# A change to a kernel

A Trainium2 kernel in raw Bass. Each change is traced through the code before it is run; then its result is given, and at the end why.

## The inputs

From the reference program:

~~~python
D_MODEL = 2048
BATCH = 1
SEQ = 256
DEPTH = 1
CTX_LEN = 256
GRID_W = 64
CHUNK = 128
EPS = 1e-6
ADA_CHUNKS = 6
R_HEADS = 8
R_DK = 64
R_DV = 128
R_QK = R_HEADS * R_DK
R_WIDTH = R_HEADS * R_DV
ROPE_BASE = 10000.0
M_HEADS = 4
M_DK = 128
M_DV = 256
M_QK = M_HEADS * M_DK
M_WIDTH = M_HEADS * M_DV
M_CONV = 3
M_N_GATES = 2 * 2 * M_HEADS
P_HEADS = 8
P_NKEYS = 128
P_EXPERTS = P_NKEYS * P_NKEYS
P_DQ = 256
P_TOPK = 16
P_BLOCK = 128
IN_SPLITS = (R_QK, R_QK, R_WIDTH, R_WIDTH, M_QK, M_QK, M_WIDTH, M_WIDTH, M_N_GATES, D_MODEL, D_MODEL)
IN_COLS = 2 * R_QK + 2 * R_WIDTH + 2 * M_QK + 2 * M_WIDTH + M_N_GATES + 2 * D_MODEL
N_MEM = 256
NEG = -1e30
POOL_WINDOWS = (2, 4, 8, 16)
POOL_GROUPS = 4
POOL_GW = D_MODEL // 8
POOL_W = POOL_GROUPS * POOL_GW
SWA_CONFIGS = ((128, 1), (512, 4), (2048, 16))
SWA_GROUPS = 3
SWA_HPG = 4
SWA_HEADS = SWA_GROUPS * SWA_HPG
HEAD_DIM = 128
SWA_QKV = SWA_HEADS * HEAD_DIM
SWA_OUT = SWA_HPG * HEAD_DIM
BLK = 128
GLA_HEADS = 4
def setup_inputs(seed=0):
    out = dict(first_inputs(seed))
    for name, value in second_inputs(seed + 1).items():
        if name != "x":
            out[name + "_2"] = value
    return out
def setup_inputs(seed=0):
    import zlib
    import numpy as np
    out = dict(_drawn_inputs(seed))
    spreads = {}
    factors = {}
    for name, (base, spread) in spreads.items():
        noise = np.random.default_rng([zlib.crc32(name.encode()), seed]).standard_normal(out[name].shape)
        drawn = base * np.exp(spread * noise) if base else spread * noise
        out[name] = jnp.asarray(drawn.astype(out[name].dtype))
    for name, factor in factors.items():
        out[name] = (out[name] * factor).astype(out[name].dtype)
    return out
~~~

## The kernel

This version passes the check below. Parts that the changes do not touch are left out, as marked.

~~~python
from contextlib import ExitStack
import numpy as np
import concourse.bass as bass
from concourse import mybir
F32 = mybir.dt.float32
F32R = mybir.dt.float32r
U32 = mybir.dt.uint32
ALU = mybir.AluOpType
ACT = mybir.ActivationFunctionType
AX = mybir.AxisListType.X
ds = bass.ds
P = 128
T = 256
TB = T // P
D = 2048
KB = D // P
CG = 512
EPS = 1e-6
SLOTS = 4
TILE_K = 4
R_HEADS, R_DK, R_DV = 8, 64, 128
# ... lines 22 to 28 left out
PEER_H, PEER_K, PEER_TOP = 8, 128, 16
HP = 2 * PEER_H
PICKS = PEER_H * PEER_TOP
# ... lines 32 to 44 left out
class Steps:
    def __init__(self, eng, sem):
        self.eng, self.sem, self.n, self.moved = eng, sem, 0, 0
    def __call__(self, ins):
        ins.then_inc(self.sem, 1)
        self.n += 1
        self.eng.wait_ge(self.sem, self.n + self.moved)
    def enter(self, i, per):
        self.first, self.per, self.moved = self.n, per, i * per
# ... lines 54 to 58 left out
    def sem(name):
        e.phase_sems.append(nc.alloc_semaphore(name=name))
        return e.phase_sems[-1]
# ... lines 62 to 146 left out
def phase_opening(nc, e):
    ring, ps, io = e.ring, e.ps, e.io
    with ExitStack() as ctx:
        sem = phase_semaphores(nc, e)
        sb = lambda name, shape, dt=F32: ctx.enter_context(nc.sbuf_tensor(name, shape, dt))
# ... lines 152 to 273 left out
        def _(act):
# ... lines 275 to 280 left out
            act.dma_start(e.ident[:], io["k_ident"]).then_inc(rows_in, 16)
# ... lines 282 to 291 left out
            for f in range(PAIRS):
                act.wait_ge(x_turned, f + 1)
                act.activation(e.hT[:, 2 * f:2 * f + 2].rearrange("p k t -> p (k t)"), ps[:, 4 + f % 2], ACT.Copy).then_inc(x_out, 1)
            act.wait_ge(ctx_turned_out, PAIRS)
            def modulate_x(k):
                if k not in summed_by_vector:
                    act.activation(x_sum(k), blocks(e.hT[:, k]), ACT.Identity, scale=e.scale1[:, k, 0:1], bias=e.ada[:, k, 0:1])
                else:
                    act.wait_ge(x_summed, summed_by_vector.index(k) + 1)
                act.activation(e.hT_hi[:, k], e.hT[:, k], ACT.Identity, scale=e.scale1[:, k, 0:1], bias=e.ada[:, k, 0:1]).then_inc(h_out, 1)
            def modulate_ctx(k):
                scale, shift = e.scale1[:, k, 1:2], e.ada[:, k, 1:2]
                act.activation(e.ch_sum[k], e.chT[:, k], ACT.Identity, scale=scale, bias=shift)
                act.activation(e.chT_hi[:, k], e.chT[:, k], ACT.Identity, scale=scale, bias=shift).then_inc(ctx_out, 1)
# ... lines 306 to 311 left out
            def columns(c):
                first, at_context = CHUNKS[c]
                if c == N - 1:
                    act.wait_ge(cond_done, ADA2 // SUM_GROUPS)
                    act.wait_ge(gates_kept, 1)
                if c == CONTEXT:
                    act.wait_ge(gates_done, 1)
                for j in range(width[c]):
                    if j < width[c] - 1:
                        act.wait_ge(tb_done, sum(width[:c]) - c + j + 1)
                    else:
                        act.wait_ge(split.free, split.free_after((c + 1) * SLOTS))
                    cols, at = (e.lat[:, j], first) if j < TB else (e.cxt[:, j - TB], at_context)
                    dst, src = cols[:, at:at + CG], out_bank(first_out[c] + j)
                    if first in (MV, MV + CG):
                        at += (first - MV) // M_DV
                        dst = cols[:, at:at + 2 * V_STRIDE].rearrange("p (h e) -> p h e", e=V_STRIDE)[:, :, 0:M_DV]
                        src = src.rearrange("p (h e) -> p h e", e=M_DV)
                    act.activation(dst, src, ACT.Copy).then_inc(cols_out, 1)
# ... lines 331 to 335 left out
                split.write_hi(act, ring, (m, base), m)
                modulate(m * TILE_K)
# ... lines 338 to 347 stand in the diff
            columns(N - 1)
        @block.gpsimd
# ... lines 350 to 364 left out
        def _(pe):
# ... lines 366 to 370 left out
            def dense_piece(m, h, j):
# ... lines 372 to 381 left out
                for kk in range(split.HALF):
                    k = t * TILE_K + h * split.HALF + kk
                    (hi, lo), w_hi, w_lo = lhs(k, j), split.hi[:, at, kk], split.lo[:, at, kk]
                    pe.matmul(out_bank(q), hi, w_hi, start=(k == 0), stop=False, skip_group_check=True)
                    pe.matmul(out_bank(q), hi, w_lo, start=False, stop=False, skip_group_check=True)
                    mm = pe.matmul(out_bank(q), lo, w_hi, start=False, stop=(k == KB - 1), skip_group_check=True)
# ... lines 388 to 402 left out
            def turn_x(f):
                for first, bank, kept, turned in ((0, 4, x_out, x_turned), (TB, 2, ctx_turned_out, ctx_turned)):
                    if f >= 2:
                        pe.wait_ge(kept, f - 1)
                    for kk in range(2):
                        for tb in range(TB):
                            tr = pe.transpose(ps[:, bank + f % 2, (kk * TB + tb) * P:(kk * TB + tb + 1) * P],
                                              normed[first + tb][:, (2 * f + kk) * P:(2 * f + kk + 1) * P], e.ident[:])
                    tr.then_inc(turned, 1)
            def turn_stage(s):
                pe.wait_ge(stage_out, s + 1)
                for i in range(TILE_K):
                    tr = pe.transpose(ps[:, 6 + s % 2, i * P:(i + 1) * P], stage_rows[:, s % 2, i * P:(i + 1) * P], e.ident[:])
                tr.then_inc(stage_turned, 1)
            def gate_columns():
                pe.wait_ge(gate_lo_ready, 1)
                for j, (hi, lo) in enumerate(((lambda k: e.hT_hi[:, k], lambda k: e.hT_lo[:, :, k]), (lambda k: e.chT_hi[:, k], lambda k: e.chT_lo[k]))):
                    for k in range(KB):
                        pe.matmul(ps[0:2 * N_GATES, 1, j * T:(j + 1) * T], w_gate_split[:, k].rearrange("p a n -> p (a n)"), hi(k),
                                  start=(k == 0), stop=(k == KB - 1), skip_group_check=True)
                        mm = pe.matmul(ps[0:N_GATES, 1, j * T:(j + 1) * T], w_gate_hi[:, k], lo(k), start=False, stop=(k == KB - 1), skip_group_check=True)
# ... lines 424 to 435 left out
            pe.transpose(ps[:, 6, 0:92], rows_b[:], e.ident[0:92, 0:92]).then_inc(rows_turned, 1)
            pe.transpose(ps[:, 7, 0:P], rows_a[:], e.ident[:]).then_inc(rows_turned, 1)
# ... lines 438 to 586 left out
class WeightSplit:
# ... lines 588 to 595 left out
    def write_hi(self, act, ring, piece, m, halves=(0, 1)):
        slot, turn = piece
        ring.arrived(act, slot, turn)
        for h in halves:
            act.wait_ge(self.free, m * 2 + (h + 1))
            act.activation(self.hi[:, self.place(slot, h)], ring.tile[:, slot, h * self.HALF:(h + 1) * self.HALF], ACT.Copy).then_inc(self.hi_ready, 1)
# ... lines 602 to 649 left out
def phase_first_block(nc, e):
    ring, ps, io, lat, cxt = e.ring, e.ps, e.io, e.lat, e.cxt
    with ExitStack() as ctx:
        sem = phase_semaphores(nc, e)
        sb = lambda name, shape, dt=F32: ctx.enter_context(nc.sbuf_tensor(name, shape, dt))
# ... lines 655 to 661 left out
        N_COLS, N_OUT = len(COLS), D // CG
# ... lines 663 to 670 left out
        GROUPS = N_COLS + 3 * N_OUT
# ... lines 672 to 734 left out
        LF_AT, SUM_AT = HEAD_AT[2], HEAD_AT[-1] + 1
        R_NORM = SUM_AT + 2
# ... lines 737 to 807 left out
        def _(pe):
# ... lines 809 to 928 left out
            def numerator(n):
# ... lines 930 to 935 left out
                for tb in range(TB):
                    blocks = [j for j in range(J) if j >= TB or j == tb or (j > tb) == (d == 1)]
                    for i, j in enumerate(blocks):
                        begin, end = i == 0, i == len(blocks) - 1
                        weight = ew[:, n % 2, j, tb * P:(tb + 1) * P]
# ... lines 941 to 952 left out
            def turn_merged(f):
# ... lines 954 to 956 left out
                for a in range(2):
                    for tb in range(TB):
                        tr = pe.transpose(ps[:, fill_bank(f), a * T + tb * P:a * T + (tb + 1) * P],
                                          gate_r(f // 2)[:, tb, (f % 2 * 2 + a) * P:(f % 2 * 2 + a + 1) * P], e.ident[:])
# ... lines 961 to 995 left out
        def _(act):
            def columns(g):
                act.wait_ge(split.free, split.free_after(M0 + tiles_at_end[g]))
                if g == 0:
                    act.wait_ge(kdec_ready, 2)
                if g == 1:
                    act.wait_ge(state_done, 1)
                for i in range(2):
                    if g == 7 + i:
                        act.wait_ge(normed, 2)
                if g == N_COLS - 1:
                    act.wait_ge(y_ready, 1)
                for tb in range(TB):
                    act.activation(cols_at[g][:, tb], ps[:, 2 * (g % 2) + tb], cols_fn[g]).then_inc(cols_out, 1)
# ... lines 1010 to 1015 left out
            def below_max(n):
# ... lines 1017 to 1021 left out
                for j in range(J):
                    x = act.activation(ew[:, n % 2, j], max_rows[:, r], ACT.Exp, scale=-1.0, bias=us[:, j, r:r + 1])
                x.then_inc(exp_ready, 1)
            def copy_hi(f, turned_sem, at, out_sem):
                act.wait_ge(turned_sem, f + 1)
                for a in range(2):
                    x = act.activation(at(2 * f + a), ps[:, fill_bank(f), a * T:(a + 1) * T].rearrange("p (b t) -> p b t", b=TB), ACT.Copy)
# ... lines 1029 to 1035 left out
            for m in range(SLOTS_ALL):
                if m + 1 < SLOTS_ALL:
                    split.write_hi(act, ring, ((m + 1) % SLOTS, base + (m + 1) // SLOTS), M0 + m + 1)
# ... lines 1039 to 1049 stand in the diff
                    if m == TURN_AT[f]:
                        act.wait_ge(turn_done, f + 1)
                        act.activation(turned[:, f].rearrange("p a t -> p (a t)"), ps[:, turn_bank[f]], ACT.Copy,
                                       scale=R_DK ** -0.5 if f in (2, 3) else 1.0).then_inc(turn_out, 1)
                if m == STATE_AT + 1:
                    act.wait_ge(state_done, 1)
                    act.activation(state, ps[:, V:V + 2].rearrange("p b (h e) -> p (b h) e", e=R_DV), ACT.Copy).then_inc(state_out, 1)
                for h in range(R_HEADS):
                    if m == OUT_AT[h]:
                        act.wait_ge(y_done, h + 1)
                        act.activation(ret_y[:, :, h * R_DV:(h + 1) * R_DV], ps[:, V + h % 2, 0:T].rearrange("p (b e) -> p b e", b=TB),
                                       ACT.Copy).then_inc(y_out, 1)
                for h in range(R_HEADS):
                    if m == HEAD_AT[h] - 1:
                        act.wait_ge(dlog_ready, h + 1)
# ... lines 1065 to 1073 stand in the diff
                        act.wait_ge(conv_ready, i + 1)
                        act.activation(convs[i][3], convs[i][3], ACT.Silu).then_inc(silu_out, 1)
                if m == SUM_AT + 2:
# ... lines 1077 to 1101 left out
            act.activation(ps[:, 6, 0:1], e.ident[:, 0:1], ACT.Sqrt)
        @block.vector
        def _(dve):
# ... lines 1105 to 1135 left out
            def weigh_ret(h):
                dve.wait_ge(dexp_ready, h + 1)
                for s in range(TB):
                    on = dti[:, h % 2, s, s * P:(s + 1) * P]
                    x = dve.tensor_tensor(on, on, e.ident[:], ALU.add)
# ... lines 1141 to 1375 left out
def phase_peer(nc, e):
    ring, ps, io, TOP = e.ring, e.ps, e.io, PEER_TOP
    with ExitStack() as ctx:
        sem = phase_semaphores(nc, e)
        sb = lambda name, shape, dt=F32: ctx.enter_context(nc.sbuf_tensor(name, shape, dt))
        base, N, NB = ring.turn, HP * PEER_K // CG, CG // P
        GROUPS, ROWS = TB * PICKS // 2, 4
        next_turn = base + N + 2 * MEM_W // CG
        PER_TB, PER_ROUTE = GROUPS // TB, TOP // 2
        ROUTES, R_PICKS = GROUPS // PER_ROUTE, TOP
# ... lines 1386 to 1389 left out
        PARTS, SPREAD_FROM = 4, 6
# ... lines 1391 to 1395 left out
        query_ends = lambda G: [u for u, part in query_parts(G) if part == PARTS - 1] if G >= 0 else []
        def lists_at(r):
            return 8 * r - 6 if r < PEER_H else 8 * PEER_H - 6 + 6 * (r - PEER_H)
        down, up = nc.alloc_sbuf_tensor_at("down_rows", [P, ROWS, D], F32, offset=e.split2_at), sb("up_rows", [P, ROWS, D])
        scores, acc = sb("key_scores", [P, HP, TB, PEER_K]), sb("expert_sum", [P, D])
# ... lines 1401 to 1414 left out
        expert, weight = sb("picked_experts", [P, TB * PICKS], U32), sb("picked_weights", [P, TB * PICKS])
        dots, share = (sb(f"pick_{n}", [P, TB * PICKS]) for n in ("dots", "share"))
        gelu = dots
# ... lines 1418 to 1427 left out
        THIRD_CHUNK, third_query = EARLY_CHUNK + 1, acc[:].rearrange("p (a n) -> p a n", a=TILE_K)
        gt2_row, GATE_ROW = spare_tile[0:1].rearrange("p a n -> p (a n)"), PER_TB - 8
        query_tile = lambda n, s: early_query[s] if n == EARLY_CHUNK else third_query if n == THIRD_CHUNK and s == 0 else ring.tile[:, s]
        diag_even, diag_odd = (lambda G: diag[:, 2 + G % 2]), (lambda G: diag[:, G % 2])
# ... lines 1432 to 1437 left out
        g_pre, xn = mem[0], (h2[:, 0], up[:, 0])
# ... lines 1439 to 1443 left out
        square_out = ps[:, 0:4].rearrange("p b n -> p (b n)")
        x1_ready, x1_squared = sem("x1_ready"), sem("x1_squared")
# ... lines 1446 to 1452 stand in the diff
        lists_read, shifted, exp_done = sem("lists_read"), sem("softmax_shifted"), sem("softmax_exp")
        picks_ready, weights_ready, go = sem("picks_ready"), sem("weights_ready"), sem("gather_go")
# ... lines 1455 to 1461 stand in the diff
        rows_in, xn_ready, xn_turned, hi_out, lo_out = sem("tail_rows_in"), sem("pre_xn_ready"), sem("pre_xn_turned"), sem("pre_hi_out"), sem("pre_lo_out")
        mem_in, mem_squares, mem_var, mem_root = sem("mem_in"), sem("mem_squares"), sem("mem_var"), sem("mem_root")
# ... lines 1464 to 1469 left out
        TAIL = PER_TB
# ... lines 1471 to 1478 left out
        XN = XF + 7
        ROW_AT = (XF - 2, XF + 3, XF + 5)
# ... lines 1481 to 1488 stand in the diff
            for s in (3, 1, 0, 2):
                if s == 1:
                    sp.wait_ge(e.split.free, e.split.free_after(e.split_tiles))
                if s == 0:
                    sp.dma_start(third_query, query_source(THIRD_CHUNK, 0)).then_inc(third_query_in, 16)
# ... lines 1494 to 1503 left out
            sp.wait_ge(dot_done, PICKS)
# ... lines 1505 to 1510 left out
            sp.wait_ge(dot_done, TB * PICKS)
# ... lines 1512 to 1527 left out
        def _(pool):
            for G in range(GROUPS):
# ... lines 1530 to 1535 left out
                for p in (2 * G, 2 * G + 1):
                    if p >= ROWS:
                        pool.wait_ge(dot_done, p - ROWS + 1)
                        pool.sem_inc(go, 1)
                    pool.indirect_dma_start(down[:, p % ROWS], None, io["peer_down"][0],
                                            bass.IndirectOffsetOnAxis(ap=expert[:, p:p + 1], axis=0)).then_inc(down_landed[p % ROWS], 16)
                if G == 0:
# ... lines 1543 to 1549 stand in the diff
            for f in range(FILLS_X - 1):
                pool.wait_ge(x2_ready, 1 + f + 1)
                pool.tensor_tensor(part(e.x[:, 1], f), part(acc[:], f), part(final_g, f), ALU.mult).then_inc(xf_ready, 1)
# ... lines 1553 to 1556 left out
        def _(pe):
            def query(u, parts):
# ... lines 1559 to 1561 left out
                for s in parts:
# ... lines 1563 to 1567 left out
                    elif nb == 0 and n == THIRD_CHUNK and s == 0:
                        pe.wait_ge(third_query_in, 16)
# ... lines 1570 to 1592 left out
            def turn_keys(n, f):
                if n >= 2:
                    pe.wait_ge(turned_out, n - 1)
                for a in range(4):
                    tr = pe.transpose(ps[:, 4 + n % 2, a * P:(a + 1) * P], keys(4 * f + a), e.ident[:])
                tr.then_inc(turned, 1)
            def turn_h2(n, tb, g):
# ... lines 1600 to 1602 left out
                for a in range(4):
                    tr = pe.transpose(ps[:, 4 + n % 2, a * P:(a + 1) * P], h2[:, tb, (4 * g + a) * P:(4 * g + a + 1) * P], e.ident[:])
                tr.then_inc(turned, 1)
            def turn_xn(tb, f):
# ... lines 1607 to 1610 left out
                for a in range(4):
                    tr = pe.transpose(ps[:, fill_bank(tb, f), a * P:(a + 1) * P], xn[tb][:, (4 * f + a) * P:(4 * f + a + 1) * P], e.ident[:])
                tr.then_inc(xn_turned, 1)
            def early_products(t):
                ring.arrived(pe, t, next_turn)
                for kk in range(TILE_K):
                    k = t * TILE_K + kk
                    mm = pe.matmul(ps[:, 0], e.hT[:, k, P:2 * P], ring.tile[:, t, kk], start=(k == 0), stop=False, skip_group_check=True)
                if t == EARLY - 1:
                    mm.then_inc(early_done, 1)
            def first_tile(t):
                split = e.split2
                pe.wait_ge(lo_out, FILLS_X + t + 1)
                for h in range(2):
# ... lines 1625 to 1629 left out
                    for kk in range(split.HALF):
                        k = t * TILE_K + h * split.HALF + kk
                        (hi, lo), w_hi, w_lo = e.h_split(k, 1), split.hi[:, at, kk], split.lo[:, at, kk]
                        pe.matmul(ps[:, 1], hi, w_hi, start=(k == 0), stop=False, skip_group_check=True)
                        pe.matmul(ps[:, 1], hi, w_lo, start=False, stop=False, skip_group_check=True)
                        mm = pe.matmul(ps[:, 1], lo, w_hi, start=False, stop=False, skip_group_check=True)
                    mm.then_inc(split.free, 1)
            def last_product(t, h, kk):
# ... lines 1638 to 1640 left out
                pe.matmul(e.last_bank(1), hi, w_hi, start=False, stop=False, skip_group_check=True)
                pe.matmul(e.last_bank(1), hi, w_lo, start=False, stop=False, skip_group_check=True)
                mm = pe.matmul(e.last_bank(1), lo, w_hi, start=False, stop=(k == KB - 1), skip_group_check=True)
# ... lines 1644 to 1667 left out
            for u in range(2, 4):
                score(u)
# ... lines 1670 to 1690 stand in the diff
                    mm.then_inc(odd_added, 1)
                for u in query_ends(G - 1):
# ... lines 1693 to 1695 left out
                if 0 <= G - MEM_TURN < KB // 2:
# ... lines 1697 to 1700 left out
                    for a in range(2):
                        for tb in range(TB):
                            tr = pe.transpose(ps[:, f % 2, (a * TB + tb) * P:(a * TB + tb + 1) * P], mem[tb][:, (2 * f + a) * P:(2 * f + a + 1) * P], e.ident[:])
                    tr.then_inc(mem_turned, 1)
                if 0 <= G - KV < KV_PIECES:
# ... lines 1706 to 1711 left out
                    for kk in range(KV_K):
                        k = t * KV_K + kk
                        for n in range(N_KV):
                            mm = pe.matmul(ps[:, 2 * n + tb], memT[:, k, tb * P:(tb + 1) * P], kv_tile(s)[:, kk, n], start=(k == 0), stop=(k == KB - 1),
                                           skip_group_check=True)
# ... lines 1717 to 1720 left out
                if G == GATE_ROW:
# ... lines 1722 to 1724 left out
                    for b in range(FILLS_X):
                        mm = pe.matmul(ps[:, b], e.ident[0:1, 0:1].to_broadcast([1, P]), part(gt2_row, b), start=True, stop=True)
                    mm.then_inc(gt2_row_spread, 1)
                for i in range(3):
                    if G == ROW_AT[i]:
# ... lines 1730 to 1734 left out
                        for b in range(FILLS_X):
                            mm = pe.matmul(ps[:, b], e.ident[32 * i:32 * i + 1, 32 * i:32 * i + 1].to_broadcast([1, P]), part(row(i), b), start=True, stop=True)
# ... lines 1737 to 1751 left out
        def _(act):
            step = e.act_step
            def copy_query(u):
# ... lines 1755 to 1762 left out
                act.activation(qT[:, u % 2, cols], ps[:, u % 2, cols], ACT.Copy).then_inc(q_out, 1)
            def copy_score(u):
                i, tbs = UNITS[u]
                act.wait_ge(s_done, u + 1)
                cols = slice(tbs[0] * P, (tbs[-1] + 1) * P)
                act.activation(scores[:, i].rearrange("p b k -> p (b k)")[:, cols], ps[:, 2 + u % 2, cols], ACT.Copy).then_inc(s_out, 1)
            def copy_keys(n, f):
                act.wait_ge(turned, n + 1)
                act.activation(keysT[:, 4 * f:4 * f + 4].rearrange("p a k -> p (a k)"), ps[:, 4 + n % 2], ACT.Copy).then_inc(turned_out, 1)
            def copy_h2(n, tb, g):
                act.wait_ge(turned, n + 1)
                act.activation(e.hT[:, 4 * g:4 * g + 4, tb * P:(tb + 1) * P], ps[:, 4 + n % 2].rearrange("p (a t) -> p a t", a=4),
                               ACT.Copy).then_inc(turned_out, 1)
            def softmax_exp(r):
                w = weight[:, r * R_PICKS:(r + 1) * R_PICKS]
                act.wait_ge(shifted, r + 1)
                act.activation(w, w, ACT.Exp).then_inc(exp_done, 1)
            def copy_hi(tb, f):
# ... lines 1781 to 1783 left out
                if tb == 0 and f < EARLY:
                    act.activation(e.hT[:, 4 * f:4 * f + 4, P:2 * P], turned_xn, ACT.Copy).then_inc(full_out, 1)
                act.activation(e.hT_hi[:, 4 * f:4 * f + 4, tb * P:(tb + 1) * P], turned_xn, ACT.Copy).then_inc(hi_out, 1)
# ... lines 1787 to 1805 left out
            for u in range(2, 4):
                copy_score(u)
# ... lines 1808 to 1837 stand in the diff
                        softmax_exp(r)
                if G == GATE_ROW + 1:
                    act.wait_ge(gt2_row_spread, 1)
                    act.activation(gt2_first, square_out, ACT.Copy).then_inc(gt2_first_in, 1)
# ... lines 1842 to 1844 left out
                for i in range(3):
                    if G == ROW_AT[i] + 1:
# ... lines 1847 to 1849 left out
                        act.activation(spread[i], square_out, ACT.Copy).then_inc(rows_out, 1)
# ... lines 1851 to 1869 left out
                if 0 <= G - MEM_SCALE < TB:
                    j = G - MEM_SCALE
                    act.wait_ge(mem_inverse, 1)
                    act.activation(mem[j], mem[j], ACT.Copy, scale=mem_rstd[:, j:j + 1]).then_inc(mem_normed, 1)
                if 0 <= G - (MEM_TURN + 1) < KB // 2:
                    f = G - (MEM_TURN + 1)
                    act.wait_ge(mem_turned, f + 1)
                    act.activation(memT[:, 2 * f], ps[:, f % 2, 0:T], ACT.Copy, scale=e.cols_b[:, 72 + 2 * f:73 + 2 * f])
                    act.activation(memT[:, 2 * f + 1], ps[:, f % 2, T:2 * T], ACT.Copy, scale=e.cols_b[:, 73 + 2 * f:74 + 2 * f]).then_inc(mem_turned_out, 1)
                if G == KV + KV_PIECES + 1:
                    act.wait_ge(kv_tb_done, 1)
                    act.wait_ge(ring.used, used_after((N + N_KV) * SLOTS, base))
                    for n in range(N_KV):
                        for tb in range(TB):
                            act.activation(e.kv[:, tb, n * CG:(n + 1) * CG], ps[:, 2 * n + tb], ACT.Copy).then_inc(kv_out, 1)
                if 0 <= G - (XN + 2) < FILLS_X:
                    copy_hi(0, G - (XN + 2))
            act.activation(unused[:], e.ident[:, 0:1], ACT.Sqrt)
            act.wait_ge(dot_done, TB * PICKS)
            e.split2.write_hi(act, ring, next_tile(0), 0, halves=(0,))
            for f in range(FILLS_X):
                act.wait_ge(x2_ready, 1 + f + 1)
                act.activation(part(up[:, 1], f), part(acc[:], f), ACT.Square, accum_out=parts[:, 0, f:f + 1]).then_inc(x2_squared, 1)
                if f:
                    act.wait_ge(xf_ready, 1 + f)
                    act.activation(part(up[:, 0], f - 1), part(e.x[:, 1], f - 1), ACT.Square, accum_out=parts[:, 1, f - 1:f]).then_inc(xf_squared, 1)
            act.wait_ge(xf_ready, 1 + FILLS_X)
            act.activation(part(up[:, 0], FILLS_X - 1), part(e.x[:, 1], FILLS_X - 1), ACT.Square, accum_out=parts[:, 1, FILLS_X - 1:]).then_inc(xf_squared, 1)
# ... lines 1898 to 1905 left out
        def _(dve):
# ... lines 1907 to 1914 left out
            def pair_list(r):
# ... lines 1916 to 1918 left out
                dve.tensor_tensor(weight[:, r * R_PICKS:(r + 1) * R_PICKS], best[:], best[:, 0:1].to_broadcast([P, TOP]), ALU.subtract).then_inc(shifted, 1)
# ... lines 1920 to 1957 left out
            def normalize(r):
                w = weight[:, r * R_PICKS:(r + 1) * R_PICKS]
# ... lines 1960 to 1962 left out
                dve.tensor_scalar(w, w, total[:], None, ALU.mult).then_inc(weights_ready, 1)
            def add_even(G):
# ... lines 1965 to 1976 stand in the diff
            def variance_xf(tb):
                step(dve.scalar_tensor_tensor(var[:, 1, tb:tb + 1], sums[:, 1, tb:tb + 1], 1.0 / D, inverse[:, tb:tb + 1], ALU.mult, ALU.mult))
# ... lines 1979 to 2014 left out
            for G in range(GROUPS):
                for p in (2 * G, 2 * G + 1):
                    dve.wait_ge(down_landed[p % ROWS], in_turn(p))
                    dve.tensor_tensor_reduce(down[:, p % ROWS], down[:, p % ROWS], h2[:, G // PER_TB], 1.0, 0.0, ALU.mult, ALU.add,
                                             dots[:, p:p + 1]).then_inc(dot_done, 1)
                for r in range(1, ROUTES):
# ... lines 2021 to 2025 left out
                    if at == 4:
                        normalize(r)
# ... lines 2028 to 2041 stand in the diff
                    dve.wait_ge(rows_out, 1)
                    dve.tensor_tensor(xf_first, e.x[:, 0], final_g, ALU.mult).then_inc(xf_ready, 1)
# ... lines 2044 to 2054 left out
                if G == MEM_SCALE - 3:
                    dve.wait_ge(mem_squares, TB)
                    dve.tensor_scalar(mem_rstd[:], mem_ss[:], 1.0 / D, EPS, ALU.mult, ALU.add).then_inc(mem_var, 1)
# ... lines 2058 to 2064 stand in the diff
            for f in range(FILLS_X):
                dve.wait_ge(bank_summed, f + 1)
                step(dve.tensor_tensor(ps[:, 4 + f], ps[:, 4 + f], part(gt2, f), ALU.mult))
                dve.tensor_tensor(part(acc[:], f), ps[:, 4 + f], part(e.x[:, 1], f), ALU.add).then_inc(x2_ready, 1)
            dve.wait_ge(x2_ready, 1 + FILLS_X)
            dve.wait_ge(xf_ready, 1 + FILLS_X - 1)
            dve.tensor_tensor(part(e.x[:, 1], FILLS_X - 1), part(acc[:], FILLS_X - 1), part(final_g, FILLS_X - 1), ALU.mult).then_inc(xf_ready, 1)
# ... lines 2072 to 2091 left out
def phase_second_projection(nc, e):
    ring, ps, io, p2 = e.ring, e.ps, e.io, e.p2
    with ExitStack() as ctx:
        sem = phase_semaphores(nc, e)
        sb = lambda name, shape, dt=F32: ctx.enter_context(nc.sbuf_tensor(name, shape, dt))
# ... lines 2097 to 2142 left out
        G, W = len(POOL_WINDOWS), 2 * P
# ... lines 2144 to 2355 left out
        def _(act):
            X, Y, U = 4, 5, 7
            def copy_out(n):
                act.wait_ge(o_done, n + 1)
                act.activation(p2[:, :, q_at(n):q_at(n) + P], ps[:, head_bank(n), 0:T].rearrange("p (b c) -> p b c", b=TB), ACT.Copy).then_inc(o_out, 1)
            def copy_qk(n):
# ... lines 2362 to 2367 left out
                act.activation(qk(n)[:, T:2 * T], ps[:, head_bank(n), T:2 * T], ACT.Copy).then_inc(qk_out, 1)
# ... lines 2369 to 2373 left out
            def copy_ex(n):
# ... lines 2375 to 2377 left out
                if n < NSWA:
                    act.activation(exT(n)[:, 0], ps[:, head_bank(n), 0:T], ACT.Copy)
                    act.activation(exT(n)[:, 1, P:T], ps[:, head_bank(n), T + P:2 * T], ACT.Copy).then_inc(ex_out, 1)
                else:
                    act.activation(exT(n).rearrange("p s t -> p (s t)"), ps[:, head_bank(n)], ACT.Copy).then_inc(ex_out, 1)
# ... lines 2383 to 2390 left out
            for m in range(SLOTS_ALL):
                if m + 1 > EARLY:
                    split.write_hi(act, ring, ((m + 1) % SLOTS, base + (m + 1) // SLOTS), m + 1)
                if m == 2 * SLOTS + 1:
                    act.wait_ge(lr_in, 16)
                    act.activation(w_lr_hi, w_lr, ACT.Copy).then_inc(lr_hi_ready, 1)
# ... lines 2397 to 2414 left out
                for h in range(H):
# ... lines 2416 to 2421 left out
                    if m == Z_AT[h] + 2:
                        act.wait_ge(rest_ready, h + 1)
                        act.activation(shrink(h), u, ACT.Exp, scale=1.0 / TAU).then_inc(exps, 1)
                        act.activation(grow(h), u, ACT.Exp, scale=-1.0 / TAU).then_inc(exps, 1)
                        act.activation(rest(h), rest(h), ACT.Exp, scale=1.0 / TAU).then_inc(exps, 1)
                    if m == GLA_AT[h] + 1:
                        act.wait_ge(kd_turned, h + 1)
                        act.activation(kd_tok(h), ps[:, U, 0:T].rearrange("p (b n) -> p b n", b=TB), ACT.Copy).then_inc(kd_out, 1)
# ... lines 2430 to 2441 left out
                for g in range(G):
                    if m == POOL_AT[g]:
# ... lines 2444 to 2447 left out
                        act.activation(pooled_T, ps[:, X], ACT.Copy).then_inc(pooled_out, 1)
        @block.vector
        def _(dve):
            step = e.dve_step
            Y, V, U = 5, 6, 7
            def columns(c):
                dve.wait_ge(split.free, split.free_after((c + 1) * SLOTS))
                for tb in range(TB):
                    dve.tensor_scalar(p2[:, tb, CHUNKS[c]:CHUNKS[c] + CG], ps[:, 2 * (c % 2) + tb], 1.0, None, ALU.mult).then_inc(cols_out, 1)
# ... lines 2457 to 2611 left out
def phase_second_merge(nc, e):
    ring, ps, io, p2 = e.ring, e.ps, e.io, e.p2
    with ExitStack() as ctx:
        sem = phase_semaphores(nc, e)
        sb = lambda name, shape: ctx.enter_context(nc.sbuf_tensor(name, shape, F32))
# ... lines 2617 to 2754 left out
        def _(act):
            def copy_hi(fill):
                act.wait_ge(turned, fill + 1)
                act.activation(hi_of(fill), bank_blocks(e, 6 + fill % 2), ACT.Copy).then_inc(hi_out, 1)
# ... lines 2759 to 2864 left out
def build(nc, io, out):
    with ExitStack() as ctx:
        sb = lambda name, shape, dt=F32: ctx.enter_context(nc.sbuf_tensor(name, shape, dt))
        rounded = lambda name, shape, at: nc.alloc_sbuf_tensor_at(name, shape, F32R, offset=at)
        sem = lambda name: ctx.enter_context(nc.semaphore(name))
        e = Shared()
        e.io, e.out = io, out
        e.ps = ctx.enter_context(nc.psum_tensor("banks", [P, 8, CG], F32))
# ... lines 2873 to 2878 left out
        e.ident = sb("identity", [P, P])
# ... lines 2880 to 2939 left out
~~~

## The check

Each version is built for the chip and then run in the instruction-level simulator with its race detector on. The run must end, and the outputs must be finite and agree with the reference within bounds. A version can fail by a data race, a semaphore race, a deadlock, NaN or inf, wrong values, a read of memory that it has not written, or a refusal by the build. The simulator fills memory that was never written with NaN and refuses most reads of bytes that still belong to an earlier tile.

## Change 1, to the kernel above

~~~diff
--- before.py
+++ after.py
@@ -338,10 +338,10 @@
             act.dma_start(e.gate_bias[:], io["m_gate_bias"][0].rearrange("a b c -> (a b c)").partition_broadcast(P)).then_inc(e.gate_bias_in, 16)
             act.dma_start(w_gate, w_in[:, MG:MG + N_GATES].rearrange("(k p) n -> p k n", p=P)).then_inc(gates_in, 16)
             for m in range(TILES):
+                if m % SLOTS == 0 and m:
+                    columns(m // SLOTS - 1)
                 if m >= SLOTS - 1:
                     split.write_hi(act, ring, ((m + 1) % SLOTS, base + (m + 1) // SLOTS), m + 1)
-                if m % SLOTS == 0 and m:
-                    columns(m // SLOTS - 1)
                 if m == 2 * SLOTS:
                     act.wait_ge(gates_in, 16)
                     act.activation(w_gate_hi, w_gate, ACT.Copy).then_inc(gate_hi_ready, 1)
@@ -1039,11 +1039,11 @@
                 for g in range(N_COLS):
                     if m == columns_at(g):
                         columns(g)
-                if m == 0:
+                if m == 1:
                     log_sigmoid_on_scalar(act, ls_sems, 1, ru, rw, lg)
                     act.wait_ge(tables, 64)
                     act.activation(rope_bank, rope, ACT.Copy).then_inc(rope_out, 1)
-                if m == 2:
+                if m == 3:
                     act.wait_ge(expo_ready, 1)
                     act.activation(dec, dec, ACT.Exp).then_inc(dec_ready, 1)
                 for f in range(8):
@@ -1065,9 +1065,9 @@
                         act.activation(dti[:, h % 2], dti[:, h % 2], ACT.Exp).then_inc(dexp_ready, 1)
                 if m == LF_AT:
                     log_sigmoid_on_scalar(act, ls_sems, 2, mu, mw, lf)
-                if m == R_NORM:
+                if m == R_NORM + 1:
                     square(1, by_head(ret_y, R_HEADS), sq_of(r_sq, R_HEADS))
-                if m == R_NORM + 1:
+                if m == R_NORM + 2:
                     root(1, r_stat)
                 for i in range(len(convs)):
                     if m == CONV_AT + i // PER_SLOT:
@@ -1446,7 +1446,7 @@
         var_ready, root_ready = sem("var2_ready"), sem("root2_ready")
         h2_ready, turned, turned_out = sem("h2_ready"), sem("h2_turned"), sem("h2_turned_out")
         early_query_in = [sem(f"early_query_in{s}") for s in range(len(early_query))]
-        third_query_in = sem("third_query_in")
+        third_query_in, odd_share_ready = sem("third_query_in"), sem("odd_share_ready")
         gt2_row_in, gt2_row_spread = sem("gt2_row_in"), sem("gt2_row_spread")
         q_done, q_out, s_done, s_out = sem("q_done"), sem("q_out"), sem("s_done"), sem("s_out")
         first_lists_read, first_picks = sem("first_lists_read"), sem("first_picks_ready")
@@ -1455,7 +1455,7 @@
         down_landed = [sem(f"down_landed{s}") for s in range(ROWS)]
         up_landed = [sem(f"up_landed{s}") for s in range(ROWS)]
         dot_done, share_ready, diag_ready = sem("dot_done"), sem("share_ready"), sem("diag_ready")
-        even_added, odd_added, sum_taken = sem("even_added"), sem("odd_added"), sem("sum_taken")
+        even_by_vector, even_by_tensor, odd_added, sum_taken = sem("even_by_vector"), sem("even_by_tensor"), sem("odd_added"), sem("sum_taken")
         gt2_first_in = sem("gt2_first_in")
         rows_spread, rows_out, x2_ready, x2_squared, xf_ready, xf_squared = sem("tail_rows_spread"), sem("tail_rows_out"), sem("x2_ready"), sem("x2_squared"), sem("xf_ready"), sem("xf_squared")
         x2_var, x2_root, bank_summed = sem("x2_var_ready"), sem("x2_root_ready"), sem("bank_summed")
@@ -1481,8 +1481,14 @@
         row = lambda i: h2[32 * i:32 * i + 1, 0]
         spread = (final_g, gt2, g_pre)
         in_turn = lambda p: 16 * (p // ROWS + 1)
-        diags = lambda G: 2 * (G + 1) if G < PER_TB else PER_TB + G + 1 + (G == GROUPS - 1)
+        PAIRED, BY_TENSOR = 2, PER_TB + 8
+        diags = lambda G: 2 * (G + 1 - PAIRED) if G < BY_TENSOR else BY_TENSOR - 2 * PAIRED + G + 1 + (G == GROUPS - 1)
         block = ctx.enter_context(phase_block(nc, e))
+        def even_done(eng, G):
+            if PAIRED <= G < BY_TENSOR:
+                eng.wait_ge(even_by_tensor, G - PAIRED + 1)
+            else:
+                eng.wait_ge(even_by_vector, G + 1 if G < PAIRED else G - BY_TENSOR + PAIRED + 1)
         @block.sync
         def _(sp):
             query_source = lambda n, s: k_tile(io["peer_query"][0], s, slice(n * CG, (n + 1) * CG))
@@ -1543,7 +1549,10 @@
                     pool.wait_ge(turned, KEYS_TURNED)
                 for p in (2 * G, 2 * G + 1):
                     if G >= 2:
-                        pool.wait_ge(odd_added if p % 2 else even_added, G - 1)
+                        if p % 2:
+                            pool.wait_ge(odd_added, G - 1)
+                        else:
+                            even_done(pool, G - 2)
                         pool.sem_inc(go, 1)
                     pool.indirect_dma_start(up[:, p % ROWS], None, io["peer_up"][0],
                                             bass.IndirectOffsetOnAxis(ap=expert[:, p:p + 1], axis=0)).then_inc(up_landed[p % ROWS], 16)
@@ -1670,21 +1679,23 @@
             query(4, range(PARTS // 2))
             for G in range(GROUPS):
                 p = 2 * G + 1
-                by_tensor = G < PER_TB or G == GROUPS - 1
-                if by_tensor:
+                if PAIRED <= G < BY_TENSOR or G == GROUPS - 1:
                     pe.wait_ge(diag_ready, diags(G) - 1)
                     pe.wait_ge(up_landed[(p - 1) % ROWS], in_turn(p - 1))
+                    if G == PER_TB:
+                        pe.wait_ge(sum_taken, 1)
                     for b in range(4):
-                        mm = pe.matmul(ps[:, 4 + b], diag_even(G), up[:, (p - 1) % ROWS, b * CG:(b + 1) * CG], start=(G == 0), stop=False, skip_group_check=True)
-                    if G < PER_TB:
-                        mm.then_inc(even_added, 1)
-                pe.wait_ge(up_landed[p % ROWS], in_turn(p))
-                pe.wait_ge(diag_ready, diags(G))
-                if G == PER_TB:
-                    pe.wait_ge(sum_taken, 1)
+                        mm = pe.matmul(ps[:, 4 + b], diag_even(G), up[:, (p - 1) % ROWS, b * CG:(b + 1) * CG], start=(G == PER_TB), stop=False, skip_group_check=True)
+                    if G < GROUPS - 1:
+                        mm.then_inc(even_by_tensor, 1)
+                if G < PAIRED:
+                    even_done(pe, G)
+                else:
+                    pe.wait_ge(up_landed[p % ROWS], in_turn(p))
+                    pe.wait_ge(diag_ready, diags(G))
                 for b in range(4):
-                    mm = pe.matmul(ps[:, 4 + b], diag_odd(G), up[:, p % ROWS, b * CG:(b + 1) * CG],
-                                   start=(G == PER_TB), stop=(G % PER_TB == PER_TB - 1), skip_group_check=True)
+                    mm = pe.matmul(ps[:, 4 + b], e.ident[:] if G < PAIRED else diag_odd(G), up[:, p % ROWS, b * CG:(b + 1) * CG],
+                                   start=(G == 0), stop=(G % PER_TB == PER_TB - 1), skip_group_check=True)
                     if G == GROUPS - 1:
                         mm.then_inc(bank_summed, 1)
                 if G < GROUPS - 1:
@@ -1808,30 +1819,28 @@
             act.activation(unused[:], e.ident[:, 0:1], ACT.Gelu)
             for G in range(GROUPS):
                 first = 2 * G
-                if G < GROUPS - 1:
-                    act.wait_ge(dot_done, first + 2)
-                    step(act.activation(gelu[:, first:first + 2], dots[:, first:first + 2], ACT.Gelu))
-                else:
-                    act.wait_ge(dot_done, first + 1)
-                    step(act.activation(gelu[:, first:first + 1], dots[:, first:first + 1], ACT.Gelu))
+                act.wait_ge(dot_done, first + 1)
+                step(act.activation(gelu[:, first:first + 1], dots[:, first:first + 1], ACT.Gelu))
                 if G % PER_ROUTE == 0:
                     act.wait_ge(weights_ready, G // PER_ROUTE + 1)
                 act.activation(share[:, first:first + 1], gelu[:, first:first + 1], ACT.Copy, scale=weight[:, first:first + 1]).then_inc(share_ready, 1)
-                if G < PER_TB or G == GROUPS - 1:
+                if PAIRED <= G < BY_TENSOR or G == GROUPS - 1:
                     act.wait_ge(share_ready, G + 1)
-                    if 2 <= G < PER_TB:
-                        act.wait_ge(even_added, G - 1)
+                    if PAIRED + 2 <= G < BY_TENSOR:
+                        even_done(act, G - 2)
                     act.activation(diag_even(G), e.ident[:], ACT.Copy, scale=share[:, first:first + 1]).then_inc(diag_ready, 1)
-                if G == GROUPS - 1:
-                    act.wait_ge(dot_done, first + 2)
-                    step(act.activation(gelu[:, first + 1:first + 2], dots[:, first + 1:first + 2], ACT.Gelu))
-                step(act.activation(share[:, first + 1:first + 2], gelu[:, first + 1:first + 2], ACT.Copy, scale=weight[:, first + 1:first + 2]))
-                if G >= 2:
+                act.wait_ge(dot_done, first + 2)
+                step(act.activation(gelu[:, first + 1:first + 2], dots[:, first + 1:first + 2], ACT.Gelu))
+                odd_share = act.activation(share[:, first + 1:first + 2], gelu[:, first + 1:first + 2], ACT.Copy, scale=weight[:, first + 1:first + 2])
+                if G < PAIRED:
+                    odd_share.then_inc(odd_share_ready, 1)
+                else:
+                    step(odd_share)
                     act.wait_ge(odd_added, G - 1)
-                act.activation(diag_odd(G), e.ident[:], ACT.Copy, scale=share[:, first + 1:first + 2]).then_inc(diag_ready, 1)
+                    act.activation(diag_odd(G), e.ident[:], ACT.Copy, scale=share[:, first + 1:first + 2]).then_inc(diag_ready, 1)
+                for u in query_ends(G - 2):
+                    copy_score(u)
                 for u in query_ends(G - 1):
-                    copy_score(u)
-                for u in query_ends(G):
                     copy_query(u)
                 for r in range(1, ROUTES):
                     if G == lists_at(r) + 3:
@@ -1965,12 +1974,19 @@
                 p = 2 * G
                 dve.wait_ge(share_ready, G + 1)
                 dve.wait_ge(up_landed[p % ROWS], in_turn(p))
-                if G == PER_TB:
-                    dve.wait_ge(sum_taken, 1)
-                    dve.tensor_scalar(acc[:], up[:, p % ROWS], share[:, p:p + 1], None, ALU.mult).then_inc(even_added, 1)
+                if G == BY_TENSOR:
+                    dve.tensor_scalar(acc[:], up[:, p % ROWS], share[:, p:p + 1], None, ALU.mult).then_inc(even_by_vector, 1)
                 else:
-                    dve.wait_ge(even_added, G)
-                    dve.scalar_tensor_tensor(acc[:], up[:, p % ROWS], share[:, p:p + 1], acc[:], ALU.mult, ALU.add).then_inc(even_added, 1)
+                    even_done(dve, G - 1)
+                    dve.scalar_tensor_tensor(acc[:], up[:, p % ROWS], share[:, p:p + 1], acc[:], ALU.mult, ALU.add).then_inc(even_by_vector, 1)
+            def pair_rows(G):
+                p = 2 * G
+                dve.wait_ge(odd_share_ready, G + 1)
+                dve.wait_ge(up_landed[(p + 1) % ROWS], in_turn(p + 1))
+                step(dve.tensor_scalar(up[:, (p + 1) % ROWS], up[:, (p + 1) % ROWS], share[:, p + 1:p + 2], None, ALU.mult))
+                dve.wait_ge(share_ready, G + 1)
+                dve.wait_ge(up_landed[p % ROWS], in_turn(p))
+                dve.scalar_tensor_tensor(up[:, (p + 1) % ROWS], up[:, p % ROWS], share[:, p:p + 1], up[:, (p + 1) % ROWS], ALU.mult, ALU.add).then_inc(even_by_vector, 1)
             def variance_x2(tb):
                 step(dve.tensor_scalar(var[:, 0, tb:tb + 1], sums[:, 0, tb:tb + 1], 1.0 / D, EPS, ALU.mult, ALU.add))
                 step(dve.reciprocal(inverse[:, tb:tb + 1], var[:, 0, tb:tb + 1]))
@@ -2028,14 +2044,16 @@
                     if at in (0, 1):
                         key_list(r, at)
                 if G == TAIL:
-                    dve.wait_ge(even_added, PER_TB)
+                    even_done(dve, PER_TB - 1)
                     dve.wait_ge(odd_added, PER_TB)
                     dve.wait_ge(gt2_first_in, 1)
                     dve.tensor_tensor(gt2_first, up_sum, gt2_first, ALU.mult).then_inc(sum_taken, 1)
                 if G == TAIL + 1:
                     dve.wait_ge(sum_taken, 1)
                     dve.tensor_tensor(e.x[:, 0], e.x[:, 0], gt2_first, ALU.add).then_inc(x2_ready, 1)
-                if PER_TB <= G < GROUPS - 1:
+                if G < PAIRED:
+                    pair_rows(G)
+                if BY_TENSOR <= G < GROUPS - 1:
                     add_even(G)
                 if G == XF:
                     dve.wait_ge(x2_squared, 1)
@@ -2058,7 +2076,7 @@
                 if G == MEM_SCALE - 1:
                     dve.wait_ge(mem_root, 1)
                     dve.reciprocal(mem_rstd[:], mem_rstd[:]).then_inc(mem_inverse, 1)
-            dve.wait_ge(even_added, GROUPS - 1)
+            even_done(dve, GROUPS - 2)
             dve.wait_ge(rows_out, 2)
             step(dve.tensor_tensor(acc[:], acc[:], gt2, ALU.mult))
             step(dve.tensor_tensor(e.x[:, 1], e.x[:, 1], acc[:], ALU.add))
~~~

### Trace

1. The hunks, in order.
   - Opening, ACT: `columns(m // SLOTS - 1)` moves ahead of `split.write_hi` for tile m+1.
   - First block, ACT: log-sigmoid and rope copy go from m=0 to 1, the `dec` exponential from 2 to 3, `square(1, ...)` and `root(1, ...)` one slot later.
   - Peer: new `odd_share_ready`; `even_added` becomes `even_by_vector` and `even_by_tensor`; PAIRED=2, BY_TENSOR=72, new `diags` and `even_done`.
   - Pool: the even-row wait uses `even_done`.
   - PE: groups 0 and 1 use the identity and one row, 2..71 and 127 use two diagonals; start flags move in banks 4..7.
   - ACT: gelu is split per pick; score and query copies move one group later.
   - DVE: `add_even` starts at 72, `pair_rows` is new, and the final waits change.

2. Opening. At m=4, `columns(0)` waits for tiles 0..3 to be freed. `write_hi` for tile 5, half 1, waits `free >= 5*2+2 = 12`; the offset of `free_after` is not printed. Tile 4 had its hi part written at m=3, and tile 3 earlier, so PE can free tiles 0..3 without tile 5. For `c == CONTEXT` there is also `gates_done`; `w_gate_hi` is written at m=8, after `columns(1)` in both orders. Whether PE places `gate_columns` after a tile whose hi part is now later stands in left-out lines. No printed line makes a cycle. `columns(N - 1)` follows the loop and keeps its order.

3. First block. Does `columns(0)`, which waits `kdec_ready`, come before the exponential now at m=3? In one trip the columns loop precedes `if m == 3`, so a call at m=3 or earlier would be circular. `columns(0)` needs group 0's tiles freed; at D=2048 and 4x128 rows a tile, a group has four tiles, which suggests m=4. `columns_at` is left out, so this is an inference. Order within the exponential chain is kept: 1 then 3.

4. The same shift against DVE. ACT at m first writes hi of tile m+1. DVE's slot numbers for log-sigmoid, `dec_ready` and `root` are left out. A DVE wait placed after the lo part of the same tile tolerates an ACT producer one trip later, if the hi and lo storage holds two tiles. That residue stays as risk, with nothing printed against it.

5. Counts of `diag_ready`. Groups 0,1 add none. G=2 adds two: `diags(2)=2`, and the even wait is for 1. G=71: 140. G=72: 72-4+73=141, one odd diagonal. G=126: 195. G=127: 68+128+1=197, even wait 196. All match the increments.

6. Counts of the even semaphores. Vector: G=0,1 give 1,2; `even_done` for 72 asks 72-72+2+1=3, met by `add_even(72)`; G=126 asks 57, and 2+55=57. Tensor: G=2..71 give 1..70; G=71 asks 70. At 127 `if G < GROUPS - 1` suppresses the increment, and the semaphore has one producer engine throughout. `odd_added` still has one increment per group below 127. No wait can be met by the wrong engine.

7. `pair_rows(0)`. Row 1 is scaled after `odd_share_ready >= 1` and `up_landed[1] >= 16`, and that write is closed by `step`. Then row 0 times `share[:, 0:1]` is added into row 1 after `share_ready >= 1` and `up_landed[0] >= 16`, incrementing `even_by_vector` to 1. PE waits for exactly that through `even_done(pe, 0)`, and multiplies `e.ident` by row 1. For G=1 the rows are 2 and 3 and the count is 2. All DVE operands are fp32 SBUF spans of 128 partitions, with a [P,1] scalar.

8. Row reuse. Pool refills row 0 for G=2 after `even_done(pool, 0)`, and row 1 after `odd_added >= 1`, which follows PE's read of the mixed row. G=74's even row waits for `even_done(pool, 72)` = 3. G=66's waits for tensor count 63, the PE read at G=64. DMA overwrites are therefore ordered behind both the vector writes and the PE reads.

9. Can DVE G=0 deadlock? It now needs ACT's odd share, which needs `dot_done >= 2`; both dots precede `pair_rows`. The up rows need Pool past `turned >= KEYS_TURNED`; the key transposes belong to PE's preparation, and no printed line ties them to `pair_rows`. G=1 needs dots 3,4, issued before its pair. The cycle does not form.

10. PSUM. G=0 odd has `start=True` in each of banks 4..7, and everything through G=63 adds. At G=64 the even matmul has `start=True` and the odd none; PE is in order. Before it stands `sum_taken >= 1`. DVE at TAIL waits `even_done(63)` = 62 and `odd_added >= 64` before reading `up_sum`. The Trainium skill's PSUM page says the first matmul of a group clears the bits of its bank, one group per bank here, so accumulation is right. Does the first write still follow the ACT copies out of banks 4,5? Its wait passes through DVE to ACT's share, which ACT's queue places after those copies. Left-out users of banks 6,7 are not visible.

11. `acc`. Even picks of groups 64..71 enter PSUM; 72..126 enter `acc`, initialised by `tensor_scalar` at 72; 127 enters PSUM. Every pick is counted once. The third query tile aliases `acc`; its overwrite moves from 64 to 72, so later. The dropped `sum_taken` wait guarded nothing of `acc` printed, and DVE itself issued it earlier.

12. Diagonals. `diag_even(4)` waits tensor count 1, the read of G=2 in the same slot. `diag_even(71)` waits for G=69. At 127, slot 3 was last read at 71, long covered by the `odd_added >= 125` wait of trip 126. `diag_odd(2)` is first use. Aliases of `diag` are left out.

13. ACT copies. At G, `copy_score` takes units ended at G-2, scored by PE in trip G-1; `copy_query` takes units ended at G-1. PE's score at G needs `q_out`, which ACT supplies at G while waiting only for PE trip G-2's `odd_added`. No cycle there. DVE's key lists wait on scores; with 54 remaining parts of units 4..17, the last ends near 49 against a list at 50 or 51, though `query_parts` is left out. The gelu split waits dot first+1, then first+2, and steps each before its share.

14. Forecast: the riskiest new access is PE's identity matmul on the row DVE rewrote in place, closed by `even_done(pe, G)`. The counts, start flags and row reuse all close. Remaining risk is a cycle in unseen DVE slots in the first block.

Verdict before the run: it passes the check (chance of passing: 72 in 100).

### Result

The version passed the check. It also gave the right result on a Trainium2 chip.

## Why change 1 passed

A near version failed with a semaphore race:

~~~text
SemaphoreRace: DVE (I-15469) increments semaphore 155:even_added from 72 to 73 and is not ordered after Pool (I-9485)'s wait for it >= 72, which can be met by PE (I-11935) (incremented it to 72) and also by this update: on hardware the wait may pass after either.
~~~

From that version to this one (the hunks that bear on the fault; 4 others are left out):

~~~diff
--- before.py
+++ after.py
@@ -1456,5 +1456,5 @@
         up_landed = [sem(f"up_landed{s}") for s in range(ROWS)]
         dot_done, share_ready, diag_ready = sem("dot_done"), sem("share_ready"), sem("diag_ready")
-        even_added, odd_added, sum_taken = sem("even_added"), sem("odd_added"), sem("sum_taken")
+        even_by_vector, even_by_tensor, odd_added, sum_taken = sem("even_by_vector"), sem("even_by_tensor"), sem("odd_added"), sem("sum_taken")
         gt2_first_in = sem("gt2_first_in")
         rows_spread, rows_out, x2_ready, x2_squared, xf_ready, xf_squared = sem("tail_rows_spread"), sem("tail_rows_out"), sem("x2_ready"), sem("x2_squared"), sem("xf_ready"), sem("xf_squared")
@@ -1485,4 +1485,9 @@
         diags = lambda G: 2 * (G + 1 - PAIRED) if G < BY_TENSOR else BY_TENSOR - 2 * PAIRED + G + 1 + (G == GROUPS - 1)
         block = ctx.enter_context(phase_block(nc, e))
+        def even_done(eng, G):
+            if PAIRED <= G < BY_TENSOR:
+                eng.wait_ge(even_by_tensor, G - PAIRED + 1)
+            else:
+                eng.wait_ge(even_by_vector, G + 1 if G < PAIRED else G - BY_TENSOR + PAIRED + 1)
         @block.sync
         def _(sp):
@@ -1545,5 +1550,8 @@
                 for p in (2 * G, 2 * G + 1):
                     if G >= 2:
-                        pool.wait_ge(odd_added if p % 2 else even_added, G - 1)
+                        if p % 2:
+                            pool.wait_ge(odd_added, G - 1)
+                        else:
+                            even_done(pool, G - 2)
                         pool.sem_inc(go, 1)
                     pool.indirect_dma_start(up[:, p % ROWS], None, io["peer_up"][0],
@@ -1680,7 +1688,7 @@
                         mm = pe.matmul(ps[:, 4 + b], diag_even(G), up[:, (p - 1) % ROWS, b * CG:(b + 1) * CG], start=(G == PER_TB), stop=False, skip_group_check=True)
                     if G < GROUPS - 1:
-                        mm.then_inc(even_added, 1)
+                        mm.then_inc(even_by_tensor, 1)
                 if G < PAIRED:
-                    pe.wait_ge(even_added, G + 1)
+                    even_done(pe, G)
                 else:
                     pe.wait_ge(up_landed[p % ROWS], in_turn(p))
@@ -1968,8 +1976,8 @@
                 dve.wait_ge(up_landed[p % ROWS], in_turn(p))
                 if G == BY_TENSOR:
-                    dve.tensor_scalar(acc[:], up[:, p % ROWS], share[:, p:p + 1], None, ALU.mult).then_inc(even_added, 1)
+                    dve.tensor_scalar(acc[:], up[:, p % ROWS], share[:, p:p + 1], None, ALU.mult).then_inc(even_by_vector, 1)
                 else:
-                    dve.wait_ge(even_added, G)
-                    dve.scalar_tensor_tensor(acc[:], up[:, p % ROWS], share[:, p:p + 1], acc[:], ALU.mult, ALU.add).then_inc(even_added, 1)
+                    even_done(dve, G - 1)
+                    dve.scalar_tensor_tensor(acc[:], up[:, p % ROWS], share[:, p:p + 1], acc[:], ALU.mult, ALU.add).then_inc(even_by_vector, 1)
             def pair_rows(G):
                 p = 2 * G
~~~

The place most likely to break is the hand-over of even picks from PE to DVE between groups 71 and 72. `add_even(72)` takes the `G == BY_TENSOR` branch and waits only for `share_ready` 73 and its landed row. Neither implies that PE has finished group 71.

In the near version both engines increment `even_added`. Two vector pairs and PE groups 2..71 bring it to 72, and DVE's group 72 makes 73. Pool waits for 72 before the even row of group 73 (pick 146) refills slot 2, which PE reads for pick 142 in group 71. If DVE increments first, 72 is reached with PE's group 71 outstanding, so the DMA could overwrite a row still being read. The message names this wait, PE's update to 72 and DVE's to 73. The overwrite itself is not run.

`even_done(pool, 71)` now waits for `even_by_tensor` at 70, which only PE can supply. The deciding rule is the message's: a wait must not be satisfiable by an increment from another engine that is ordered neither after the wait nor after the increments it counts.

The kernel before the change also shared `even_added`. There DVE's first add came after TAIL's wait for `even_added` at `PER_TB`, and `dve.wait_ge(sum_taken, 1)` followed. With the hand-over at 72, TAIL's wait at group 64 no longer covers PE's last increments, and the `sum_taken` wait is gone.

The trace in hindsight. The forecast was right. Step 6 decided it: separate producers, with 70 tensor increments and vector counts 3 and 57 all recounting correctly. Step 8 tied counts to row reuse but tested groups 2, 66 and 74, not the critical refill for 73.

Step 13 is false in "waiting only for PE trip G-2's `odd_added`": before `copy_query`, ACT may also wait in `copy_score` for `s_done`, supplied in PE trip G-1, and for `even_done(act, G - 2)`. Its conclusion of no cycle still stands.

Steps 2, 3, 4, 10, 12 and 13 rested partly on left-out lines. The pass settles those doubts for this build: no deadlock from the shifted slots or the delayed score copies, and no reported conflict in the diagonals' storage or in banks 6 and 7.

To carry over. When the hand-over group between two engines that increment one counting semaphore is moved, check whether the second engine's first increment is still ordered after the first engine's last one. If it is not, each wait near the boundary that is meant to count only the first engine's increments needs a count that only that engine can supply, unless the second engine's increment is ordered after that wait or after the increments it counts.
